# A change to a kernel

A Trainium2 kernel in Tile. Each change is traced through the code before it is run; then its result is given, and at the end why.

## The inputs

From the reference program:

~~~python
D_MODEL = 2048
BATCH = 1
SEQ = 512
DEPTH = 1
DEC_BATCH = 1
DEC_SEQ = 64
PAST_LEN = 128
CHUNK = 64
N_HEADS = 8
HEAD_DIM = 128
D_SB = N_HEADS * HEAD_DIM
POOL_WINDOWS = (2, 4, 8, 16)
N_POOL_GROUPS = len(POOL_WINDOWS)
D_POOL = 1024
POOL_GROUP = D_POOL // N_POOL_GROUPS
POOL_OUT = D_MODEL // N_POOL_GROUPS
POOL_PAST = max(POOL_WINDOWS) - 1
D_IN = 3 * D_SB + D_POOL + 2 * D_MODEL
D_FF = -(-8 * D_MODEL // (3 * 256)) * 256
DN_ALPHA = (2 * DEPTH) ** 0.25
DN_BETA = (8 * DEPTH) ** -0.25
Q_BLOCK = 128
LN_EPS = 1e-5
kernel_name = "stickbreak_pool_hybrid_stream_step"
_first_inputs = setup_inputs
_narrow_inputs = setup_inputs
~~~

## The kernel

This version passes the check below. Parts that the changes do not touch are left out, as marked.

~~~python
from contextlib import ExitStack
import concourse.bass as bass
import concourse.tile as tile
from concourse import bass_isa, mybir
from concourse._compat import with_exitstack
from concourse.masks import make_identity
F32 = mybir.dt.float32
F32R = mybir.dt.float32r
AF = mybir.ActivationFunctionType
OP = mybir.AluOpType
PSUM = bass.MemoryType.PSUM
P = 128
D = 2048
KT = 16
TP = 512
TS = 64
T = TP + TS
HS = (320, 256)
HOFF = (0, 320)
NH = 8
PAST = 128
DFF = 5632
NF = DFF // P
WINS = (2, 4, 8, 16)
ALPHA = 2.0 ** 0.25
EPS = 1e-5
QSCALE = 128.0 ** -0.5
def split3(ap, a):
    return ap.rearrange("p (a b) -> p a b", a=a)
@with_exitstack
def tile_trunk(ctx, tc, x_prompt, x_sample, c_prompt, c_sample, cache_k, cache_v, state_pool,
# ... lines 32 to 35 left out
    sb = ctx.enter_context(tc.tile_pool(name="sb", bufs=1))
    pp = ctx.enter_context(tc.tile_pool(name="pp", bufs=1, space=PSUM))
    dp = ctx.enter_context(tc.tile_pool(name="dp", bufs=1, space=bass.MemoryType.DRAM))
    ctx.enter_context(tc.manual_schedule())
    w_ada_v = w_ada[0].rearrange("(k p) n -> p k n", p=P)
    w_in_v = w_in[0].rearrange("(k p) n -> p k n", p=P)
# ... lines 42 to 46 left out
    XH = [None, None]
    XL = [[None] * 8, [None] * 8]
    def new_xh(hf, dt=F32R):
        XH[hf] = sb.tile([P, KT, HS[hf]], dt, name="xh", tag=f"xh{hf}")
        return XH[hf]
    def new_xl(hf, i, dt=F32R):
        XL[hf][i] = sb.tile([P, 2, HS[hf]], dt, name="xl", tag=f"xl{hf}_{i}")
        return XL[hf][i]
    def xl(hf, j):
        return XL[hf][j // 2][:, j % 2, :]
    RAW = [sb.tile([P, 2048], F32, name=f"raw{i}") for i in range(3)]
    HI = [sb.tile([P, 2048], F32R, name=f"hi{i}") for i in range(2)]
    LO = [sb.tile([P, 2048], F32R, name=f"lo{i}") for i in range(2)]
    def region(tag, shape, dt=F32):
        return sb.tile(shape, dt, name=tag, tag=tag)
    def f(ap):
        return ap.bitcast(F32)
    MM = [pp.tile([P, 1024], F32, name=f"mm{i}") for i in range(2)]
    AT = [pp.tile([P, 512], F32, name=f"at{i}") for i in range(4)]
    AXD = [dp.tile([P, KT, n], F32, name=f"axd{i}") for i, n in enumerate(HS)]
    ADAD = dp.tile([1, 2, 8192], F32, name="adad")
    ident = sb.tile([P, P], F32, name="ident")
    tri = sb.tile([P, P], F32, name="tri")
    ones = sb.tile([P, P], F32, name="ones")
    vt1 = sb.tile([P, P], F32, name="vt1")
    vt2 = sb.tile([P, 48], F32, name="vt2")
    stT = sb.tile([P, 8, 15], F32, name="stT")
    csil = sb.tile([P, 32], F32, name="csil")
    shsc = sb.tile([P, 2, KT, 2], F32, name="shsc")
    mods = sb.tile([P, 2, 64], F32, name="mods")
    small = sb.tile([P, 48], F32, name="small")
    icnt, nhalf, mv = small[:, 0:15], small[:, 15:16], small[:, 16:20]
    st6 = small[:, 20:44].rearrange("p (a b) -> p a b", a=4)
    c4 = sb.tile([P, 192], F32R, name="c4")
    misc = sb.tile([P, 3072], F32, name="misc")
    class Carve:
        def __init__(self, t, at=0):
            self.t, self.o = t, at
        def __call__(self, n):
            self.o += n
            assert self.o <= self.t.shape[1], self.o
            return self.t[:, self.o - n:self.o]
    def split(hi, lo, src, eng=None):
        nc.scalar.activation(hi, src, AF.Copy)
        (eng or nc.vector).tensor_tensor(lo, src, f(hi), op=OP.subtract)
    class Ring:
        def __init__(self, slots):
            self.slots, self.items, self.done, self.nl, self.nu = slots, [], [], 0, 0
        def add(self, ap):
            self.items.append(ap)
            self.done.append(False)
        def view(self, i):
            kk, cols = self.items[i].shape[1], self.items[i].shape[2]
            return split3(self.slots[i % len(self.slots)][:, :kk * cols], kk)
        def load(self):
            n = len(self.slots)
            while self.nl < len(self.items) and (self.nl < n or self.done[self.nl - n]):
                nc.sync.dma_start(self.view(self.nl), self.items[self.nl])
                self.nl += 1
        def release(self, i):
            self.done[i] = True
            self.load()
        def use(self):
            self.nu += 1
            return self.nu - 1
    class Weights(Ring):
        def __init__(self, slots, pairs, engs=(None,)):
            super().__init__(slots)
            self.ready, self.pairs, self.engs = [], pairs, engs
        def advance(self):
            if self.nu < len(self.items):
                i = self.use()
                raw = self.view(i)
                kk, n = raw.shape[1], raw.shape[1] * raw.shape[2]
                hi, lo = (split3(t[:, :n], kk) for t in self.pairs[i % len(self.pairs)])
                split(hi, lo, raw, nc.gpsimd if fill.bg and fill.bg[0][0] == "mod" else self.engs[i % len(self.engs)])
                self.release(i)
                self.ready.append((hi, lo))
        def take(self, ahead=True):
            depth = len(self.pairs) - 1 if ahead else 1
            while len(self.ready) < depth and self.nu < len(self.items):
                self.advance()
            b = self.ready.pop(0)
            if ahead:
                self.advance()
            return b
    PAIRS = [(HI[t][:, o:o + 1024], LO[t][:, o:o + 1024]) for t in range(2) for o in (0, 1024)]
    q = Weights([RAW[t][:, o:o + 1024] for t in range(2) for o in (0, 1024)], PAIRS)
    qa = Ring([RAW[2][:, 0:1024], RAW[2][:, 1024:2048]])
    class Fill:
        def __init__(self):
            self.n = 0
            self.todo = []
            self.slow = []
            self.bg = []
            self.credit = 0.0
            self.last = 0
            self.rate = 0.2
        def at(self, slot, fn):
            self.todo.append((self.n + slot, fn))
            self.todo.sort(key=lambda e: e[0])
        def tick(self):
            while self.todo and self.todo[0][0] <= self.n:
                self.todo.pop(0)[1]()
            for _ in range(2 if len(self.slow) > 17 else 1):
                if self.slow:
                    self.slow.pop(0)()
            self.step()
            self.n += 1
# ... lines 156 to 170 left out
        def flush_bg(self):
            while self.bg:
                self.bg.pop(0)[2]()
        def flush(self):
            while self.todo:
                self.todo.pop(0)[1]()
        def flush_slow(self):
            while self.slow:
                self.slow.pop(0)()
    fill = Fill()
    state = {"ps": 0}
    def next_ps():
        state["ps"] += 1
        return MM[state["ps"] % 2]
    def reg(ps, slot, hf, n=None):
        n = HS[hf] if n is None else n
        return ps[:, 512 - n:512] if slot == 0 else ps[:, 512:512 + n]
    def mm_steps(outs, wh, wl, col, ks, xk, xs, first=True, last=True):
        n = len(ks)
        for i, k in enumerate(ks):
            s, e = first and i == 0, last and i == n - 1
            cw = slice(col, col + P)
            for o, (xh, xl) in zip(outs, xs):
                nc.tensor.matmul(o, wh[:, k, cw], xh(xk + k), start=s, stop=False)
            for o, (xh, xl) in zip(outs, xs):
                nc.tensor.matmul(o, wh[:, k, cw], xl(xk + k), start=False, stop=False)
            for o, (xh, xl) in zip(outs, xs):
                nc.tensor.matmul(o, wl[:, k, cw], xh(xk + k), start=False, stop=e)
            fill.tick()
    def xsel(hf):
        return (lambda k: XH[hf][:, k, :], lambda k: xl(hf, k))
    XS = [xsel(0), xsel(1)]
    def k16(outs, xs):
        for b in range(2):
            mm_steps(outs, *q.take(), 0, range(8), 8 * b, xs, first=b == 0, last=b == 1)
    def full_tile(ps=None):
        ps = next_ps() if ps is None else ps
        ada_block()
        ada_block()
        k16([reg(ps, 0, 0), reg(ps, 1, 1)], XS)
        return ps[:, 192:768]
    def newton_rsqrt(out, var, n, tmp):
        v, y = tmp
        nc.vector.tensor_scalar_add(v, var, EPS)
        nc.scalar.preload_act_table_set("natural_log_exp_and_others")
        nc.scalar.activation(y, v, AF.Ln)
        nc.scalar.activation(out, y, AF.Exp, scale=-0.5)
        nc.vector.tensor_tensor(y, v, out, op=OP.mult)
        nc.vector.tensor_tensor(y, y, out, op=OP.mult)
        nc.vector.tensor_scalar(y, y, -0.5, 1.5, op0=OP.mult, op1=OP.add)
        nc.vector.tensor_tensor(out, out, y, op=OP.mult)
    def small_rstd(n):
        nc.vector.tensor_scalar_add(mv[:n, 2:3], mv[:n, 1:2], EPS)
        nc.gpsimd.tensor_tensor(mv[:n, 3:4], mv[:n, 2:3], nhalf[:n], op=OP.pow)
    late = {}
    for g in range(32):
        for kb in range(4):
            qa.add(w_ada_v[:, kb * 4:kb * 4 + 4, 4096 + 256 * g:4096 + 256 * g + 256])
    def ada_block():
        if qa.nu == len(qa.items):
            return
        i = qa.use()
        grp, kb = divmod(i, 4)
        raw = qa.view(i)
        acc = split3(late["acc"][grp % 2], 2)
        def madd(k, v):
            s = csil[:, v * 16 + kb * 4 + k:v * 16 + kb * 4 + k + 1]
            if kb == 0 and k == 0:
                nc.vector.tensor_scalar(acc[:, v, :], raw[:, k, :], s, None, op0=OP.mult)
            else:
                nc.vector.scalar_tensor_tensor(acc[:, v, :], raw[:, k, :], s, acc[:, v, :],
                                               op0=OP.mult, op1=OP.add)
            if k == 3 and v == 1:
                qa.release(i)
                if kb == 3:
                    nc.gpsimd.partition_all_reduce(late["red"], late["acc"][grp % 2], P, bass_isa.ReduceOp.add)
                    nc.gpsimd.dma_start(ADAD[:, :, 256 * grp:256 * grp + 256], split3(late["red"][0:1, :], 2)[0:1])
        fill.slow += [lambda k=k, v=v: madd(k, v) for k in range(4) for v in range(2)]
    def add16(v, c0):
        for b in range(2):
            q.add(v[:, 8 * b:8 * b + 8, c0:c0 + P])
    for h in range(1, NH):
        for part in range(3):
            add16(w_in_v, part * 1024 + h * P)
    gcols = {("A", j): 4096 + j * P for j in range(16)}
    gcols.update({("B", j): 6144 + j * P for j in range(16)})
    add16(w_in_v, gcols["B", 0])
    add16(w_in_v, gcols["A", 0])
    add16(w_in_v, gcols["B", 1])
    for hf in range(2):
        for j in range(16):
            q.add(w_sb_v[:, :, j * P:j * P + P])
    GATES = {0: [(1, "A")]}
    GATES.update({g: [(4 * g, "B"), (4 * g, "A")] for g in range(1, 4)})
    GDONE = {(0, "B"), (0, "A"), (1, "B")}
    for g in range(4):
        for c in range(2):
            add16(w_in_v, 3072 + (2 * g + c) * P)
        for j, t in GATES[g]:
            add16(w_in_v, gcols[t, j])
            GDONE.add((j, t))
        q.add(w_pool[0, g].rearrange("(k p) n -> p k n", p=P))
        for j in range(4 * g, 4 * g + 4):
            for t in "BA":
                if (j, t) not in GDONE:
                    add16(w_in_v, gcols[t, j])
    for hf in (1, 0):
        for j in range(16):
            add16(w_out_v, j * P)
    for hf in (1, 0):
# ... lines 281 to 285 left out
    for c in range(2, 11):
        for ft in range(4 * c, 4 * c + 4):
            add16(w_gate_v, ft * P)
            add16(w_up_v, ft * P)
        for hf in range(2 if c == 10 else 1):
            for b in range(8):
                q.add(w_down_v[:, 4 * c:4 * c + 4, b * 256:b * 256 + 256])
    xt0 = new_xh(0, F32).rearrange("p a b -> p (a b)")
    xt1 = new_xh(1, F32).rearrange("p a b -> p (a b)")
    xt2 = region("oc", [P, 5120])
    xtok = [xt0[:, 0:2048], xt0[:, 2048:4096], xt1[:, 0:2048], xt1[:, 2048:4096], xt2[:, 0:2048]]
    ntok = [128, 128, 128, 128, 64]
    cv = Carve(misc)
    t1, t2, t3, zz = cv(128), cv(128), cv(1024), cv(128)
    e4 = small[:, 44:46]
    cv.o = 0
    mu_r, rs_r = cv(576), cv(576)
    cv.o = 1408
    arow = cv(512)
    ut = [cv(576), cv(576)]
    wraw = xt2[:, 4096:4864]
    wsp = region("late", [P, 2, 768], F32R)
    nc.scalar.dma_start(t1[0:96, :], b_ada[0].rearrange("(a b) -> a b", b=P))
    nc.scalar.dma_start(t1[96:112, :], c_prompt[0].rearrange("(a b) -> a b", b=P))
    nc.scalar.dma_start(t1[112:128, :], c_sample[0].rearrange("(a b) -> a b", b=P))
    for i in range(4):
        nc.sync.dma_start(xtok[i], x_prompt[0, 128 * i:128 * i + 128, :])
    nc.sync.dma_start(xtok[4][0:64, :], x_sample[0])
    nc.scalar.dma_start(t2[0:16, :], pool_scale[0].rearrange("(a b) -> a b", b=P))
    nc.scalar.dma_start(t2[16:32, :], ln1_g[0].rearrange("(a b) -> a b", b=P))
    nc.scalar.dma_start(t2[32:48, :], ln1_b[0].rearrange("(a b) -> a b", b=P))
    nc.scalar.dma_start(t3[0:15, :], state_pool[0, 0])
    make_identity(nc, ident)
    nc.gpsimd.memset(ones, 1.0)
    nc.gpsimd.memset(nhalf, -0.5)
    nc.gpsimd.affine_select(out=tri, in_=ones, compare_op=OP.is_gt, fill=0.0, base=0,
                            pattern=[[-1, P]], channel_multiplier=1)
    nc.gpsimd.iota(icnt, pattern=[[1, 15]], base=1, channel_multiplier=0, allow_small_or_imprecise_dtypes=True)
    nc.vector.reciprocal(icnt, icnt)
    nc.gpsimd.memset(zz, 0.0)
    halves = [t[:, o:o + 1024] for t in (RAW[0], RAW[1], RAW[2], xt2[:, 2048:4096]) for o in (0, 1024)]
    q0 = Weights(halves, PAIRS,
                 (None, nc.gpsimd, None, nc.gpsimd, None, None, nc.gpsimd, None))
    for i in range(8):
        for part in range(2):
            for kb in range(4):
                c0 = part * 2048 + i * 256
                q0.add(w_ada_v[:, kb * 4:kb * 4 + 4, c0:c0 + 256])
    def load_w(i):
        v = wraw.rearrange("p (c k n) -> p c k n", c=3, k=2)
        for c in range(3):
            nc.sync.dma_start(v[:, c], w_in_v[:, 2 * i:2 * i + 2, 1024 * c:1024 * c + P])
    q0.load()
    nc.tensor.transpose(AT[3][:, 0:128], t1, ident)
    nc.vector.tensor_copy(vt1, AT[3][:, 0:128])
    nc.scalar.activation(csil, vt1[:, 96:128], AF.Silu)
    c4v = c4[:, 0:64].rearrange("p (k f) -> p f k", f=4)
    csv = split3(csil, 2)
    nc.scalar.activation(c4[:, 64:192], zz, AF.Copy)
    split(c4v[:, 0:2, :], c4v[:, 2:4, :], csv)
    nc.vector.tensor_tensor(e4[0:4, :], ident[0:4, 0:2], ident[0:4, 2:4], op=OP.add)
    axt0 = region("oa", [P, KT, 320])
    axt1 = [region(t, [P, 8, 256]) for t in ("ob0", "ob1")]
    def axt(hf, j, n, a, e):
        return axt0[:, j:j + n, a:e] if hf == 0 else axt1[j // 8][:, j % 8:j % 8 + n, a:e]
    bank = {"n": 0}
    def stats(i):
        n = ntok[i]
        xt = xtok[i][0:n]
        for s in range(4):
            nc.vector.bn_stats(st6[0:n, s, :], xt[:, s * 512:s * 512 + 512])
        nc.vector.bn_aggr(mv[0:n, 0:2], st6[0:n])
        small_rstd(n)
    def xpose(i):
        n = ntok[i]
        t0 = 128 * i if i < 4 else TP
        for b in range(4):
            p = AT[bank["n"] % 4]
            bank["n"] += 1
            for jj in range(4):
                j = 4 * b + jj
                nc.tensor.transpose(p[:, jj * n:jj * n + n], xtok[i][0:n, j * P:j * P + P], ident[0:n, 0:n])
            pv = split3(p[:, 0:4 * n], 4)
            for hf in range(2):
                a, e = max(t0, HOFF[hf]), min(t0 + n, HOFF[hf] + HS[hf])
                if a < e:
                    nc.scalar.activation(axt(hf, 4 * b, 4, a - HOFF[hf], e - HOFF[hf]), pv[:, :, a - t0:e - t0],
                                         AF.Copy, scale=ALPHA)
        p = MM[i % 2]
        nc.tensor.matmul(p[:, 0:n], mv[0:n, 0:1].to_broadcast([n, P]), ident[0:n, 0:n], start=True, stop=True)
        nc.tensor.matmul(p[:, 512:512 + n], mv[0:n, 3:4].to_broadcast([n, P]), ident[0:n, 0:n], start=True, stop=True)
        nc.vector.tensor_scalar(mu_r[:, t0:t0 + n], p[:, 0:n], ALPHA, None, op0=OP.mult)
        nc.vector.tensor_scalar(rs_r[:, t0:t0 + n], p[:, 512:512 + n], 1.0 / ALPHA, None, op0=OP.mult)
    for i in range(5):
        stats(i)
        if i == 0:
            nc.tensor.transpose(AT[3][:, 128:176], t2[0:48, :], ident[0:48, 0:48])
            nc.vector.tensor_copy(vt2, AT[3][:, 128:176])
            for c in range(8):
                nc.tensor.transpose(AT[3][:, 256 + 15 * c:271 + 15 * c], t3[0:15, c * P:c * P + P], ident[0:15, 0:15])
            nc.vector.tensor_copy(stT.rearrange("p a b -> p (a b)"), AT[3][:, 256:376])
        xpose(i)
    PS0 = [(reg(t, 0, 0), reg(t, 1, 1)) for t in MM] + [(AT[0][:, 192:512], AT[1][:, 0:256])]
    SEG = [[(0, 320, 0)], [(0, 192, 0), (192, 256, 1)]]
    def ada_minis(i):
        pm = AT[2 + i % 2][:, 0:8]
        for part in range(2):
            for jj in range(2):
                c = part * 4 + jj * 2
                nc.tensor.matmul(pm[:, c:c + 2], arow[0:4, part * 256 + jj * P:part * 256 + jj * P + P],
                                 e4[0:4, :], start=True, stop=True)
        pv = pm.rearrange("p (s j v) -> p s j v", s=2, j=2)
        for part in range(2):
            b = vt1[:, part * 16 + 2 * i:part * 16 + 2 * i + 2][:, :, None].to_broadcast([P, 2, 2])
            nc.vector.scalar_tensor_tensor(shsc[:, part, 2 * i:2 * i + 2, :], pv[:, part], float(part), b,
                                           op0=OP.add, op1=OP.add)
    def center_x(j):
        for hf in range(2):
            o = HOFF[hf]
            nc.gpsimd.tensor_tensor(ut[j % 2][:, o:o + HS[hf]], axt(hf, j, 1, 0, HS[hf])[:, 0, :],
                                    mu_r[:, o:o + HS[hf]], op=OP.subtract)
    def make_u(i):
        pieces = []
        def scale(j):
            t = ut[j % 2]
            for hf in range(2):
                for a, e, v in SEG[hf]:
                    o = HOFF[hf]
                    nc.vector.scalar_tensor_tensor(t[:, o + a:o + e], t[:, o + a:o + e], shsc[:, 1, j, v:v + 1],
                                                   rs_r[:, o + a:o + e], op0=OP.mult, op1=OP.mult)
                    nc.scalar.activation(XH[hf][:, j, a:e], t[:, o + a:o + e], AF.Identity, bias=shsc[:, 0, j, v:v + 1])
        def low(j):
            t = ut[j % 2]
            for hf in range(2):
                for a, e, v in SEG[hf]:
                    o = HOFF[hf]
                    nc.vector.scalar_tensor_tensor(xl(hf, j)[:, a:e], t[:, o + a:o + e], shsc[:, 0, j, v:v + 1],
                                                   f(XH[hf][:, j, a:e]), op0=OP.add, op1=OP.subtract)
        for hf in range(2):
            if i == 0:
                new_xh(hf)
            new_xl(hf, i)
        return [lambda: scale(2 * i), lambda: scale(2 * i + 1), lambda: low(2 * i), lambda: low(2 * i + 1)]
    def split_w(i):
        split(wsp[:, 0], wsp[:, 1], wraw)
    def prog(i, c, k):
        w = [wsp[:, s].rearrange("p (c k n) -> p c k n", c=3, k=2)[:, c] for s in range(2)]
        mm_steps(PS0[c], w[0], w[1], 0, [k], 2 * i, XS,
                 first=i + k == 0, last=i == 7 and k == 1)
    center_x(0)
    center_x(1)
    for i in range(10):
        ps = AT[2 + i % 2]
        u = []
        if 1 <= i <= 8:
            u = make_u(i - 1)
        for b in range(8):
            if i < 8:
                wh, wl = q0.take()
                part, kb = divmod(b, 4)
                for k in range(4):
                    kk = kb * 4 + k
                    o = ps[:, part * 256:part * 256 + 256]
                    nc.tensor.matmul(o, c4[:, 4 * kk:4 * kk + P], wh[:, k, :], start=kk == 0, stop=False)
                    nc.tensor.matmul(o, c4[:, 4 * kk:4 * kk + P], wl[:, k, :], start=False, stop=kk == 15)
            if i == 0 and b == 2:
                load_w(0)
            if 1 <= i <= 8:
                if b == 0:
                    nc.vector.tensor_copy(arow[0:4, :], AT[2 + (i - 1) % 2][0:4, :])
                if b == 1:
                    ada_minis(i - 1)
                if 2 <= b < 6:
                    u[b - 2]()
                if 4 <= b < 6 and i < 8:
                    center_x(2 * i + b - 4)
            if i >= 2 and b >= 2:
                prog(i - 2, (b - 2) // 2, b % 2)
        if i == 7:
            qa.load()
            q.load()
        if 1 <= i <= 8:
            split_w(i - 1)
            if i < 8:
                load_w(i)
    nc.sync.dma_start(AXD[0], axt0)
    for i in range(2):
        nc.sync.dma_start(AXD[1][:, 8 * i:8 * i + 8, :], axt1[i])
    lt = Carve(region("late", [P, 1536]))
    late["acc"], late["red"] = [lt(512), lt(512)], lt(512)
    nc.scalar.preload_act_table_set("natural_log_exp_and_others")
    o0 = region("oa", [P, 2, 8, 320], F32R)
    o1 = [region(t, [P, 8, 256], F32R) for t in ("ob0", "ob1")]
    ohl = [(o0[:, 0], o0[:, 1]), (o1[0], o1[1])]
    oc = Carve(region("oc", [P, 5120]))
    qT, kT, vT, bA, bB = oc(576), oc(640), oc(640), oc(1408), oc(1408)
    cv = Carve(misc)
    v_tok, k_tok, ckT = cv(640), cv(640), cv(128)
    CK = [cv(128), cv(128)]
    CV = [cv(128), cv(128)]
    cv.o = 0
    sigA = [None, cv(576)]
    cv.o = 640
    sigB = [None, cv(576)]
    y3 = cv(576)
    cv.o = 1920
    sigA[0], sigB[0] = cv(576), cv(576)
    nc.gpsimd.memset(kT[:, 576:640], 0.0)
    nc.gpsimd.memset(vT[:, 576:640], 0.0)
    def load_cache(h):
        nc.gpsimd.dma_start(CK[h % 2], cache_k[0, 0, h])
        nc.gpsimd.dma_start(CV[h % 2], cache_v[0, 0, h])
    CB = [(0, 512), (512, 448), (960, 448)]
    BLK = [(0, 0, 0), (1, 512, 128), (2, 960, 256), (2, 1216, 384)]
    POFF = [0, 512, 960, 1216]
    PBANK = [(0, 0), (1, 0), (2, 0), (2, 256)]
    PASTC, NEWC = 896, 1344
    def bankof(c):
        b = 0 if c < 512 else (1 if c < 960 else 2)
        return b, c - (0, 512, 960)[b]
    def psl(c, n):
        b, o = bankof(c)
        return AT[b][:, o:o + n]
    def attention(h):
        def f_tp1():
            p = AT[3]
            nc.tensor.transpose(p[:, 0:128], CK[h % 2], ident)
            nc.tensor.transpose(p[:, 128:256], kT[:, 512:640], ident)
            nc.tensor.transpose(p[:, 256:384], vT[:, 512:640], ident)
            nc.scalar.activation(ckT, p[:, 0:128], AF.Copy)
            nc.scalar.activation(k_tok[:, 512:640], p[:, 128:256], AF.Copy)
            nc.scalar.activation(v_tok[:, 512:640], p[:, 256:384], AF.Copy)
        def f_tpv():
            p = AT[2]
            for b in range(4):
                nc.tensor.transpose(p[:, b * P:b * P + P], vT[:, b * P:b * P + P], ident)
            nc.scalar.activation(v_tok[:, 0:512], p, AF.Copy)
            nc.gpsimd.dma_start(v_prompt[0, 0, h].rearrange("(b p) d -> p b d", p=P), split3(v_tok[:, 0:512], 4))
            nc.gpsimd.dma_start(v_sample[0, 0, h], v_tok[0:64, 512:640])
        def f_tpk():
            p = AT[3]
            for b in range(4):
                nc.tensor.transpose(p[:, b * P:b * P + P], kT[:, b * P:b * P + P], ident)
            nc.scalar.activation(k_tok[:, 0:512], p, AF.Copy)
            nc.gpsimd.dma_start(k_prompt[0, 0, h].rearrange("(b p) d -> p b d", p=P), split3(k_tok[:, 0:512], 4))
            nc.gpsimd.dma_start(k_sample[0, 0, h], k_tok[0:64, 512:640])
        def f_z(b):
            nc.tensor.matmul(psl(POFF[b], TP - b * P), kT[:, b * P:b * P + P], qT[:, b * P:TP], start=True, stop=True)
        def f_zs():
            nc.tensor.matmul(psl(NEWC, 64), kT[:, 512:640], qT[:, TP:T], start=True, stop=True)
            nc.tensor.matmul(psl(PASTC, 64), ckT, qT[:, TP:T], start=True, stop=True)
# ... lines 537 to 550 left out
        def f_s(b):
            n = TP - b * P
            o = psl(POFF[b], n)
            for b2 in range(b, 4):
                nc.tensor.matmul(o[:, (b2 - b) * P:n], tri if b2 == b else ones, bA[:, POFF[b2]:POFF[b2] + TP - b2 * P],
                                 start=b2 == b, stop=b2 == 3)
        def f_ss():
            nc.tensor.matmul(psl(NEWC, 64), tri, bA[:, NEWC:NEWC + 64], start=True, stop=True)
            nc.tensor.matmul(psl(PASTC, 64), tri, bA[:, PASTC:PASTC + 64], start=True, stop=False)
            nc.tensor.matmul(psl(PASTC, 64), ones, bA[:, NEWC:NEWC + 64], start=False, stop=True)
        def f_w():
            for i, (c, n) in enumerate(CB):
                nc.vector.tensor_tensor(bB[:, c:c + n], bB[:, c:c + n], AT[i][:, 0:n], op=OP.subtract)
            nc.scalar.activation(bB, bB, AF.Exp)
        def f_av():
            for b in range(4):
                nc.tensor.matmul(AT[0][:, b * P:TP], v_tok[:, b * P:b * P + P], bB[:, POFF[b]:POFF[b] + TP - b * P],
                                 start=b == 0, stop=b == 3)
            nc.tensor.matmul(AT[1][:, 0:64], CV[h % 2], bB[:, PASTC:PASTC + 64], start=True, stop=False)
            nc.tensor.matmul(AT[1][:, 0:64], v_tok[:, 512:640], bB[:, NEWC:NEWC + 64], start=False, stop=True)
            for hf, a, n, src in ((0, 0, 320, AT[0][:, 0:320]), (1, 0, 192, AT[0][:, 320:512]),
                                  (1, 192, 64, AT[1][:, 0:64])):
                split(ohl[hf][0][:, h, a:a + n], ohl[hf][1][:, h, a:a + n], src)
        fill.at(1, f_tp1)
        fill.at(1, f_tpv)
        fill.at(3, lambda: f_z(0))
        fill.at(4, lambda: f_z(1))
        fill.at(6, f_tpk)
        fill.at(7, lambda: f_z(2))
        fill.at(7, lambda: f_z(3))
        fill.at(8, f_zs)
        fill.at(8, f_el)
        for i, b in enumerate((0, 1, 2, 3)):
            fill.at(30 + i, lambda b=b: f_s(b))
        fill.at(34, f_ss)
        fill.at(34, f_w)
        fill.at(45, f_av)
        if h + 2 < NH:
            fill.at(47, lambda: load_cache(h + 2))
    load_cache(0)
    load_cache(1)
    for h in range(NH):
        for c, (dst, scale) in enumerate(((qT, QSCALE), (kT[:, 0:576], 1.0), (vT[:, 0:576], 1.0))):
            if h or c < 2:
                ps = full_tile() if h else MM[c][:, 192:768]
                nc.scalar.activation(dst, ps, AF.Copy, scale=scale)
            else:
                nc.scalar.activation(dst[:, 0:320], PS0[2][0], AF.Copy)
                nc.scalar.activation(dst[:, 320:576], PS0[2][1], AF.Copy)
        attention(h)
    ps = full_tile()
    nc.scalar.activation(sigB[0], ps, AF.Copy)
    ps = full_tile()
    nc.scalar.activation(sigA[0], ps, AF.Copy)
    ps = full_tile()
    nc.scalar.activation(sigB[1], ps, AF.Copy)
    MV = [None, None]
    osel = [(lambda k, hf=hf: ohl[hf][0][:, k, :], lambda k, hf=hf: ohl[hf][1][:, k, :]) for hf in range(2)]
    for hf in range(2):
        n = HS[hf]
        def ya_evac(ps, j):
            if j == 0:
                MV[hf] = region("oc" if hf == 0 else "oa", [P, KT, n])
            nc.scalar.activation(MV[hf][:, j:j + 2, :].rearrange("p a b -> p (a b)"), ps[:, 512 - n:512 + n], AF.Copy)
        j0 = 0
        if hf == 0:
            blks = [q.take(False) for _ in range(4)]
            pss = [next_ps(), next_ps()]
            for j in range(4):
                mm_steps([reg(pss[j // 2], j % 2, hf)], *blks[j], 0, range(7), 0, [osel[hf]], last=False)
            fill.flush()
            for j in range(4):
                mm_steps([reg(pss[j // 2], j % 2, hf)], *blks[j], 0, range(7, 8), 0, [osel[hf]], first=False)
                if j < 3:
                    q.advance()
                if j % 2:
                    ya_evac(pss[j // 2], j - 1)
            j0 = 4
        for j in range(j0, 16, 2):
            ada_block()
            ps = next_ps()
            for s in range(2):
                mm_steps([reg(ps, s, hf)], *q.take(), 0, range(8), 0, [osel[hf]])
            ya_evac(ps, j)
    dhl = region("ob0", [P, 2, 2, 576], F32R)
    DH, DL = dhl[:, 0], dhl[:, 1]
    ob = Carve(region("ob1", [P, 2104]))
    pb, sw = ob(606), [ob(606), ob(606)]
    tail, pout = ob(30), ob(256)
    dsel = [(lambda k, hf=hf: DH[:, k, HOFF[hf]:HOFF[hf] + HS[hf]],
             lambda k, hf=hf: DL[:, k, HOFF[hf]:HOFF[hf] + HS[hf]]) for hf in range(2)]
    yts = [sw[0][:, 0:576], sw[1][:, 0:576], pb[:, 0:576], y3]
    nc.scalar.activation(sigB[0], sigB[0], AF.Sigmoid)
    nc.scalar.activation(sigA[0], sigA[0], AF.Sigmoid)
    nc.scalar.activation(sigB[1], sigB[1], AF.Sigmoid)
    def pool_channel(g, c, ps):
        win = WINS[g]
        ct = 2 * g + c
        nc.scalar.activation(pb[:, 15:527], ps[:, 0:512], AF.Copy)
        nc.scalar.activation(pb[:, 542:606], ps[:, 512:576], AF.Copy)
        nc.gpsimd.memset(pb[:, 0:15], 0.0)
        nc.vector.tensor_copy(pb[:, 527:542], stT[:, ct, :])
        nc.vector.tensor_copy(tail[:, 0:15], pb[:, 512:527])
        nc.vector.tensor_copy(tail[:, 15:30], pb[:, 591:606])
        s, w, i = pb, 1, 0
        while w < win:
# ... lines 657 to 661 left out
        nc.vector.scalar_tensor_tensor(d[:, 0:512], s[:, 15:527], 1.0 / win, pb[:, 15:527],
                                       op0=OP.mult, op1=OP.subtract)
        nc.vector.scalar_tensor_tensor(d[:, 512:576], s[:, 542:606], 1.0 / win, pb[:, 542:606],
                                       op0=OP.mult, op1=OP.subtract)
        nc.vector.tensor_tensor(s[:, 15:14 + win], s[:, 15:14 + win], icnt[:, 0:win - 1], op=OP.mult)
        nc.vector.tensor_tensor(d[:, 0:win - 1], s[:, 15:14 + win], pb[:, 15:14 + win], op=OP.subtract)
        split(DH[:, c, :], DL[:, c, :], d[:, 0:576])
        def outs():
            nc.tensor.transpose(AT[3][0:30, 0:128], tail, ident)
            po = pout[0:30, (ct % 2) * P:(ct % 2) * P + P]
            nc.vector.tensor_copy(po, AT[3][0:30, 0:128])
            nc.gpsimd.dma_start(pool_prompt[0, 0, :, ct * P:ct * P + P], po[0:15, :])
            nc.gpsimd.dma_start(pool_sample[0, 0, :, ct * P:ct * P + P], po[15:30, :])
        fill.at(6, outs)
    def gate(j, t):
        ps = full_tile()
        nc.scalar.activation((sigA if t == "A" else sigB)[j % 2], ps, AF.Sigmoid)
    mt = misc[:, 1792:1920]
    mb = small[:, 44:46]
    def make_mb():
        nc.vector.tensor_reduce(mb[:, 0:1], vt2[:, 32:48], axis=mybir.AxisListType.X, op=OP.add)
        nc.tensor.matmul(AT[2][:, 0:1], ones, mb[:, 0:1], start=True, stop=True)
        nc.vector.tensor_scalar(vt2[:, 32:48], vt2[:, 32:48], AT[2][:, 0:1], None, op0=OP.subtract)
        nc.vector.tensor_scalar(mb[:, 1:2], AT[2][:, 0:1], ALPHA, None, op0=OP.mult)
    def load_mods():
        nc.gpsimd.dma_start(mt, ADAD.rearrange("o v (t n) -> (o v t) n", n=P))
    def make_mods():
        nc.tensor.transpose(AT[0][:, 0:128], mt, ident)
        bb = vt1[:, 32:96][:, None, :].to_broadcast([P, 2, 64])
        nc.vector.tensor_tensor(mods, split3(AT[0][:, 0:128], 2), bb, op=OP.add)
        nc.vector.tensor_scalar_add(mods[:, :, 32:48], mods[:, :, 32:48], 1.0)
    nc.gpsimd.memset(ones, 1.0 / D)
    fill.at(12, make_mb)
    for g in range(4):
        for c in range(2):
            ps = full_tile()
            pool_channel(g, c, ps)
        for j, t in GATES[g]:
# ... lines 700 to 714 left out
        for jj in range(4):
            j = 4 * g + jj
            y = yts[jj]
            if g == 3 and jj == 2:
                fill.flush_slow()
                load_mods()
            if g == 3 and jj == 3:
                fill.at(8, make_mods)
            if (j, "B") not in GDONE:
                gate(j, "B")
            nc.gpsimd.tensor_tensor(y, y, sigB[j % 2], op=OP.mult)
            if (j, "A") not in GDONE:
                gate(j, "A")
            for hf in range(2):
                m = MV[hf][:, j, :]
                sl = slice(HOFF[hf], HOFF[hf] + HS[hf])
                nc.vector.tensor_tensor(m, m, sigA[j % 2][:, sl], op=OP.mult)
                (nc.vector if j >= 14 else nc.gpsimd).tensor_tensor(m, m, y[:, sl], op=OP.add)
    fill.flush()
    def modv(kind, j, v):
        c = {"g1": 0, "sh2": 16, "sc2": 32, "g2": 48}[kind] + j
        return mods[:, v, c:c + 1]
    cv = Carve(misc)
    axb = [cv(640), cv(640)]
    cv.o = 2048
    SR = [cv(320), cv(256)]
    s1_t = cv(320)
    cv.o = 1280
    nwt = [cv(320), cv(320)]
    lt = Carve(region("late", [P, 1536]))
    s2_t, rs_t, sqt = lt(320), lt(320), [lt(320), lt(320)] + nwt
    def load_ax(hf, j2):
        n = HS[hf]
        nc.gpsimd.dma_start(split3(axb[j2 % 2][:, 0:2 * n], 2), AXD[hf][:, 2 * j2:2 * j2 + 2, :])
    load_ax(1, 0)
    load_ax(1, 1)
    def split_m(hf, k4):
        nc.scalar.activation(XH[hf][:, k4:k4 + 4, :], MV[hf][:, k4:k4 + 4, :], AF.Copy)
        for k2 in (k4, k4 + 2):
            nc.vector.tensor_tensor(XL[hf][k2 // 2], MV[hf][:, k2:k2 + 2, :], f(XH[hf][:, k2:k2 + 2, :]),
                                    op=OP.subtract)
    for k4 in range(0, 16, 4):
        split_m(1, k4)
        fill.bg.append(("v", 1.6, lambda k4=k4: split_m(0, k4)))
    R0 = region("oa", [P, KT, 320])
    R1 = [region(t, [P, 8, 256]) for t in ("ob0", "ob1")]
    def res(hf, j):
        return R0[:, j, :] if hf == 0 else R1[j // 8][:, j % 8, :]
    def ln_chain(hf):
        n = HS[hf]
# ... lines 765 to 768 left out
        def pe(*pairs):
            def go():
                for src, dst in pairs:
                    nc.tensor.matmul(dst, ones, src, start=True, stop=True)
            steps.append(("pe", 0, go))
        def st(cost, f, kind="v"):
            steps.append((kind, cost, f))
        def acc(eng, s, j, t):
            if j == 0:
                eng.tensor_copy(s, t)
            else:
                eng.tensor_tensor(s, s, t, op=OP.add)
        def center(j):
            x, t = res(hf, j), sqt[j % 4][:, 0:n]
            nc.vector.tensor_tensor(x, x, mean, op=OP.subtract)
            nc.scalar.activation(t, x, AF.Square)
            acc(nc.gpsimd, s2, j, t)
        def affine(j):
            x, t = res(hf, j), sqt[j % 4][:, 0:n]
            nc.vector.scalar_tensor_tensor(x, x, vt2[:, 16 + j:17 + j], rs, op0=OP.mult, op1=OP.mult)
            nc.scalar.activation(x, x, AF.Identity, bias=vt2[:, 32 + j:33 + j])
            nc.scalar.activation(t, x, AF.Square)
            acc(nc.gpsimd, s2, j, t)
            if j:
                acc(nc.vector, s1, j - 1, res(hf, j - 1))
            if j == 15:
                acc(nc.vector, s1, j, x)
        def rstd2():
            t = sqt[0][:, 0:n]
            nc.scalar.activation(t, mean, AF.Square)
            nc.vector.tensor_tensor(t, var, t, op=OP.subtract)
            newton_rsqrt(rs, t, n, nw)
# ... lines 801 to 826 left out
    for hf in (1, 0):
# ... lines 828 to 849 left out
    def down_evac(hf, j, o):
        for a, e, v in SEG[hf]:
            x = res(hf, j)[:, a:e]
            nc.vector.scalar_tensor_tensor(x, o[:, a:e], modv("g2", j, v), x, op0=OP.mult, op1=OP.add)
    cv = Carve(misc)
    sgh = [cv(320), cv(320)]
    hth = [cv(320), cv(320)]
    cv = Carve(misc)
    sgf = [cv(576), cv(576)]
    htf = [cv(576), cv(576)]
    for hf in (1, 0):
# ... lines 861 to 881 left out
    def bcast(v):
        return bass.AP(tensor=v.tensor, offset=v.offset, ap=[[0, P], [1, D]])
# ... lines 884 to 905 left out
    ABANK = AT
    MBANK = [MM[i][:, 512 * s:512 * s + 512] for i in range(2) for s in range(2)]
# ... lines 908 to 949 left out
_INS = ['x_prompt', 'x_sample', 'c_prompt', 'c_sample', 'cache_k', 'cache_v', 'state_pool',
        'w_ada', 'b_ada', 'w_in', 'w_sb_out', 'w_pool', 'pool_scale', 'w_out', 'ln1_g', 'ln1_b',
        'w_gate', 'w_up', 'w_down', 'ln2_g', 'ln2_b']
_OUTS = [((1, 512, 2048), 'float32'), ((1, 64, 2048), 'float32'),
         ((1, 1, 8, 512, 128), 'float32'), ((1, 1, 8, 512, 128), 'float32'), ((1, 1, 15, 1024), 'float32'),
         ((1, 1, 8, 64, 128), 'float32'), ((1, 1, 8, 64, 128), 'float32'), ((1, 1, 15, 1024), 'float32')]
def kernel(**inputs):
# ... lines 957 to 963 left out
    for name in _INS:
        a = _np.ascontiguousarray(inputs[name])
        arrays[f"in_{name}_dram"] = a
        args.append(nc.dram_tensor(f"in_{name}_dram", a.shape, _mybir.dt.from_np(a.dtype), kind="ExternalInput").ap())
    for i, (shape, dtype) in enumerate(_OUTS):
        dt = _mybir.dt.from_np(_np.dtype(dtype))
        args.append(nc.dram_tensor(f"out_{i}_dram", shape, dt, kind="ExternalOutput").ap())
# ... lines 971 to 975 left out
~~~

## The check

Each version is built for the chip and then run in the instruction-level simulator with its race detector on. The run must end, and the outputs must be finite and agree with the reference within bounds. A version can fail by a data race, a semaphore race, a deadlock, NaN or inf, wrong values, a read of memory that it has not written, or a refusal by the build. The simulator fills memory that was never written with NaN and refuses most reads of bytes that still belong to an earlier tile. Tile gives a tile its slot at its first write; tiles of one tag take their slots in the order in which the code first writes them, while other ready work may be reordered; a deadlock over slots is found when the kernel is built.

## Change 1, to the kernel above

~~~diff
--- before.py
+++ after.py
@@ -66,8 +66,6 @@
     AXD = [dp.tile([P, KT, n], F32, name=f"axd{i}") for i, n in enumerate(HS)]
     ADAD = dp.tile([1, 2, 8192], F32, name="adad")
     ident = sb.tile([P, P], F32, name="ident")
-    tri = sb.tile([P, P], F32, name="tri")
-    ones = sb.tile([P, P], F32, name="ones")
     vt1 = sb.tile([P, P], F32, name="vt1")
     vt2 = sb.tile([P, 48], F32, name="vt2")
     stT = sb.tile([P, 8, 15], F32, name="stT")
@@ -77,8 +75,8 @@
     small = sb.tile([P, 48], F32, name="small")
     icnt, nhalf, mv = small[:, 0:15], small[:, 15:16], small[:, 16:20]
     st6 = small[:, 20:44].rearrange("p (a b) -> p a b", a=4)
-    c4 = sb.tile([P, 192], F32R, name="c4")
-    misc = sb.tile([P, 3072], F32, name="misc")
+    c4 = region("to", [P, 256], F32R)
+    misc = sb.tile([P, 2816], F32, name="misc")
     class Carve:
         def __init__(self, t, at=0):
             self.t, self.o = t, at
@@ -185,17 +183,17 @@
     def reg(ps, slot, hf, n=None):
         n = HS[hf] if n is None else n
         return ps[:, 512 - n:512] if slot == 0 else ps[:, 512:512 + n]
-    def mm_steps(outs, wh, wl, col, ks, xk, xs, first=True, last=True):
+    def mm_steps(outs, wh, wl, col, ks, xk, xs, first=True, last=True, join=(), hold=()):
         n = len(ks)
         for i, k in enumerate(ks):
             s, e = first and i == 0, last and i == n - 1
             cw = slice(col, col + P)
-            for o, (xh, xl) in zip(outs, xs):
-                nc.tensor.matmul(o, wh[:, k, cw], xh(xk + k), start=s, stop=False)
+            for u, (o, (xh, xl)) in enumerate(zip(outs, xs)):
+                nc.tensor.matmul(o, wh[:, k, cw], xh(xk + k), start=s and u not in join, stop=False)
             for o, (xh, xl) in zip(outs, xs):
                 nc.tensor.matmul(o, wh[:, k, cw], xl(xk + k), start=False, stop=False)
-            for o, (xh, xl) in zip(outs, xs):
-                nc.tensor.matmul(o, wl[:, k, cw], xh(xk + k), start=False, stop=e)
+            for u, (o, (xh, xl)) in enumerate(zip(outs, xs)):
+                nc.tensor.matmul(o, wl[:, k, cw], xh(xk + k), start=False, stop=e and u not in hold)
             fill.tick()
     def xsel(hf):
         return (lambda k: XH[hf][:, k, :], lambda k: xl(hf, k))
@@ -254,7 +252,6 @@
             add16(w_in_v, part * 1024 + h * P)
     gcols = {("A", j): 4096 + j * P for j in range(16)}
     gcols.update({("B", j): 6144 + j * P for j in range(16)})
-    add16(w_in_v, gcols["B", 0])
     add16(w_in_v, gcols["A", 0])
     add16(w_in_v, gcols["B", 1])
     for hf in range(2):
@@ -299,12 +296,11 @@
     t1, t2, t3, zz = cv(128), cv(128), cv(1024), cv(128)
     e4 = small[:, 44:46]
     cv.o = 0
-    mu_r, rs_r = cv(576), cv(576)
-    cv.o = 1408
-    arow = cv(512)
+    rs_r, arow = cv(576), cv(512)
+    cv.o = 1536
     ut = [cv(576), cv(576)]
-    wraw = xt2[:, 4096:4864]
-    wsp = region("late", [P, 2, 768], F32R)
+    wraw = xt2[:, 4096:5120]
+    wsp = region("late", [P, 2, 1024], F32R)
     nc.scalar.dma_start(t1[0:96, :], b_ada[0].rearrange("(a b) -> a b", b=P))
     nc.scalar.dma_start(t1[96:112, :], c_prompt[0].rearrange("(a b) -> a b", b=P))
     nc.scalar.dma_start(t1[112:128, :], c_sample[0].rearrange("(a b) -> a b", b=P))
@@ -316,25 +312,22 @@
     nc.scalar.dma_start(t2[32:48, :], ln1_b[0].rearrange("(a b) -> a b", b=P))
     nc.scalar.dma_start(t3[0:15, :], state_pool[0, 0])
     make_identity(nc, ident)
-    nc.gpsimd.memset(ones, 1.0)
     nc.gpsimd.memset(nhalf, -0.5)
-    nc.gpsimd.affine_select(out=tri, in_=ones, compare_op=OP.is_gt, fill=0.0, base=0,
-                            pattern=[[-1, P]], channel_multiplier=1)
     nc.gpsimd.iota(icnt, pattern=[[1, 15]], base=1, channel_multiplier=0, allow_small_or_imprecise_dtypes=True)
     nc.vector.reciprocal(icnt, icnt)
     nc.gpsimd.memset(zz, 0.0)
     halves = [t[:, o:o + 1024] for t in (RAW[0], RAW[1], RAW[2], xt2[:, 2048:4096]) for o in (0, 1024)]
     q0 = Weights(halves, PAIRS,
-                 (None, nc.gpsimd, None, nc.gpsimd, None, None, nc.gpsimd, None))
+                 (None, nc.gpsimd) * 4)
     for i in range(8):
         for part in range(2):
             for kb in range(4):
                 c0 = part * 2048 + i * 256
                 q0.add(w_ada_v[:, kb * 4:kb * 4 + 4, c0:c0 + 256])
     def load_w(i):
-        v = wraw.rearrange("p (c k n) -> p c k n", c=3, k=2)
-        for c in range(3):
-            nc.sync.dma_start(v[:, c], w_in_v[:, 2 * i:2 * i + 2, 1024 * c:1024 * c + P])
+        v = wraw.rearrange("p (c k n) -> p c k n", c=4, k=2)
+        for c, c0 in enumerate((0, 1024, 2048, gcols["B", 0])):
+            nc.sync.dma_start(v[:, c], w_in_v[:, 2 * i:2 * i + 2, c0:c0 + P])
     q0.load()
     nc.tensor.transpose(AT[3][:, 0:128], t1, ident)
     nc.vector.tensor_copy(vt1, AT[3][:, 0:128])
@@ -356,6 +349,7 @@
             nc.vector.bn_stats(st6[0:n, s, :], xt[:, s * 512:s * 512 + 512])
         nc.vector.bn_aggr(mv[0:n, 0:2], st6[0:n])
         small_rstd(n)
+        nc.gpsimd.tensor_scalar(xt, xt, mv[0:n, 0:1], None, op0=OP.subtract)
     def xpose(i):
         n = ntok[i]
         t0 = 128 * i if i < 4 else TP
@@ -372,9 +366,7 @@
                     nc.scalar.activation(axt(hf, 4 * b, 4, a - HOFF[hf], e - HOFF[hf]), pv[:, :, a - t0:e - t0],
                                          AF.Copy, scale=ALPHA)
         p = MM[i % 2]
-        nc.tensor.matmul(p[:, 0:n], mv[0:n, 0:1].to_broadcast([n, P]), ident[0:n, 0:n], start=True, stop=True)
         nc.tensor.matmul(p[:, 512:512 + n], mv[0:n, 3:4].to_broadcast([n, P]), ident[0:n, 0:n], start=True, stop=True)
-        nc.vector.tensor_scalar(mu_r[:, t0:t0 + n], p[:, 0:n], ALPHA, None, op0=OP.mult)
         nc.vector.tensor_scalar(rs_r[:, t0:t0 + n], p[:, 512:512 + n], 1.0 / ALPHA, None, op0=OP.mult)
     for i in range(5):
         stats(i)
@@ -385,8 +377,13 @@
                 nc.tensor.transpose(AT[3][:, 256 + 15 * c:271 + 15 * c], t3[0:15, c * P:c * P + P], ident[0:15, 0:15])
             nc.vector.tensor_copy(stT.rearrange("p a b -> p (a b)"), AT[3][:, 256:376])
         xpose(i)
-    PS0 = [(reg(t, 0, 0), reg(t, 1, 1)) for t in MM] + [(AT[0][:, 192:512], AT[1][:, 0:256])]
+        if i >= 2:
+            q0.advance()
+    PS0 = [(MM[0][:, 192:512], MM[0][:, 512:768]), (MM[1][:, 192:512], MM[0][:, 768:1024]),
+           (AT[0][:, 0:320], MM[1][:, 512:768]), (AT[1][:, 0:320], MM[1][:, 768:1024])]
     SEG = [[(0, 320, 0)], [(0, 192, 0), (192, 256, 1)]]
+    for t in MM:
+        nc.tensor.matmul(t[:, 512:1024], zz, zz[:, None, :].to_broadcast([P, 4, P]), start=True, stop=False)
     def ada_minis(i):
         pm = AT[2 + i % 2][:, 0:8]
         for part in range(2):
@@ -399,11 +396,6 @@
             b = vt1[:, part * 16 + 2 * i:part * 16 + 2 * i + 2][:, :, None].to_broadcast([P, 2, 2])
             nc.vector.scalar_tensor_tensor(shsc[:, part, 2 * i:2 * i + 2, :], pv[:, part], float(part), b,
                                            op0=OP.add, op1=OP.add)
-    def center_x(j):
-        for hf in range(2):
-            o = HOFF[hf]
-            nc.gpsimd.tensor_tensor(ut[j % 2][:, o:o + HS[hf]], axt(hf, j, 1, 0, HS[hf])[:, 0, :],
-                                    mu_r[:, o:o + HS[hf]], op=OP.subtract)
     def make_u(i):
         pieces = []
         def scale(j):
@@ -411,7 +403,7 @@
             for hf in range(2):
                 for a, e, v in SEG[hf]:
                     o = HOFF[hf]
-                    nc.vector.scalar_tensor_tensor(t[:, o + a:o + e], t[:, o + a:o + e], shsc[:, 1, j, v:v + 1],
+                    nc.vector.scalar_tensor_tensor(t[:, o + a:o + e], axt(hf, j, 1, a, e)[:, 0, :], shsc[:, 1, j, v:v + 1],
                                                    rs_r[:, o + a:o + e], op0=OP.mult, op1=OP.mult)
                     nc.scalar.activation(XH[hf][:, j, a:e], t[:, o + a:o + e], AF.Identity, bias=shsc[:, 0, j, v:v + 1])
         def low(j):
@@ -429,49 +421,61 @@
     def split_w(i):
         split(wsp[:, 0], wsp[:, 1], wraw)
     def prog(i, c, k):
-        w = [wsp[:, s].rearrange("p (c k n) -> p c k n", c=3, k=2)[:, c] for s in range(2)]
+        w = [wsp[:, s].rearrange("p (c k n) -> p c k n", c=4, k=2)[:, c] for s in range(2)]
         mm_steps(PS0[c], w[0], w[1], 0, [k], 2 * i, XS,
-                 first=i + k == 0, last=i == 7 and k == 1)
-    center_x(0)
-    center_x(1)
-    for i in range(10):
+                 first=i + k == 0, last=i == 7 and k == 1,
+                 join=(1,), hold=() if c % 2 else (1,))
+    def arow_copy(i):
+        nc.vector.tensor_copy(arow[0:4, :], AT[2 + i % 2][0:4, :])
+    PROG = [(c, k) for c in range(4) for k in range(2)]
+    for i in range(8):
         ps = AT[2 + i % 2]
-        u = []
-        if 1 <= i <= 8:
-            u = make_u(i - 1)
+        u = make_u(i - 1) if i else []
         for b in range(8):
-            if i < 8:
-                wh, wl = q0.take()
-                part, kb = divmod(b, 4)
-                for k in range(4):
-                    kk = kb * 4 + k
-                    o = ps[:, part * 256:part * 256 + 256]
-                    nc.tensor.matmul(o, c4[:, 4 * kk:4 * kk + P], wh[:, k, :], start=kk == 0, stop=False)
-                    nc.tensor.matmul(o, c4[:, 4 * kk:4 * kk + P], wl[:, k, :], start=False, stop=kk == 15)
+            wh, wl = q0.take()
+            part, kb = divmod(b, 4)
+            for k in range(4):
+                kk = kb * 4 + k
+                o = ps[:, part * 256:part * 256 + 256]
+                nc.tensor.matmul(o, c4[:, 4 * kk:4 * kk + P], wh[:, k, :], start=kk == 0, stop=False)
+                nc.tensor.matmul(o, c4[:, 4 * kk:4 * kk + P], wl[:, k, :], start=False, stop=kk == 15)
             if i == 0 and b == 2:
                 load_w(0)
-            if 1 <= i <= 8:
+            if i:
                 if b == 0:
-                    nc.vector.tensor_copy(arow[0:4, :], AT[2 + (i - 1) % 2][0:4, :])
-                if b == 1:
+                    arow_copy(i - 1)
+                if b == 2:
                     ada_minis(i - 1)
-                if 2 <= b < 6:
-                    u[b - 2]()
-                if 4 <= b < 6 and i < 8:
-                    center_x(2 * i + b - 4)
-            if i >= 2 and b >= 2:
-                prog(i - 2, (b - 2) // 2, b % 2)
-        if i == 7:
-            qa.load()
-            q.load()
-        if 1 <= i <= 8:
-            split_w(i - 1)
-            if i < 8:
-                load_w(i)
+                if 3 <= b < 7:
+                    u[b - 3]()
+                if b == 7:
+                    split_w(i - 1)
+                    load_w(i)
+            if i >= 2:
+                prog(i - 2, *PROG[b])
+    qa.load()
+    q.load()
+    arow_copy(7)
+    for b in range(2):
+        prog(6, *PROG[b])
+    ada_minis(7)
+    u = make_u(7)
+    for b in range(2, 8):
+        prog(6, *PROG[b])
+        if b < 6:
+            u[b - 2]()
+    split_w(7)
+    for c, k in PROG:
+        prog(7, c, k)
     nc.sync.dma_start(AXD[0], axt0)
     for i in range(2):
         nc.sync.dma_start(AXD[1][:, 8 * i:8 * i + 8, :], axt1[i])
-    lt = Carve(region("late", [P, 1536]))
+    to = region("to", [P, 256])
+    tri, ones = to[:, 0:P], to[:, P:2 * P]
+    nc.gpsimd.memset(ones, 1.0)
+    nc.gpsimd.affine_select(out=tri, in_=ones, compare_op=OP.is_gt, fill=0.0, base=0,
+                            pattern=[[-1, P]], channel_multiplier=1)
+    lt = Carve(region("late", [P, 2048]))
     late["acc"], late["red"] = [lt(512), lt(512)], lt(512)
     nc.scalar.preload_act_table_set("natural_log_exp_and_others")
     o0 = region("oa", [P, 2, 8, 320], F32R)
@@ -481,14 +485,14 @@
     qT, kT, vT, bA, bB = oc(576), oc(640), oc(640), oc(1408), oc(1408)
     cv = Carve(misc)
     v_tok, k_tok, ckT = cv(640), cv(640), cv(128)
+    CV = [cv(128), cv(128)]
     CK = [cv(128), cv(128)]
-    CV = [cv(128), cv(128)]
     cv.o = 0
     sigA = [None, cv(576)]
     cv.o = 640
     sigB = [None, cv(576)]
     y3 = cv(576)
-    cv.o = 1920
+    cv.o = 1664
     sigA[0], sigB[0] = cv(576), cv(576)
     nc.gpsimd.memset(kT[:, 576:640], 0.0)
     nc.gpsimd.memset(vT[:, 576:640], 0.0)
@@ -591,15 +595,15 @@
     load_cache(1)
     for h in range(NH):
         for c, (dst, scale) in enumerate(((qT, QSCALE), (kT[:, 0:576], 1.0), (vT[:, 0:576], 1.0))):
-            if h or c < 2:
-                ps = full_tile() if h else MM[c][:, 192:768]
-                nc.scalar.activation(dst, ps, AF.Copy, scale=scale)
+            if h:
+                nc.scalar.activation(dst, full_tile(), AF.Copy, scale=scale)
             else:
-                nc.scalar.activation(dst[:, 0:320], PS0[2][0], AF.Copy)
-                nc.scalar.activation(dst[:, 320:576], PS0[2][1], AF.Copy)
+                nc.scalar.activation(dst[:, 0:320], PS0[c][0], AF.Copy, scale=scale)
+                nc.scalar.activation(dst[:, 320:576], PS0[c][1], AF.Copy, scale=scale)
+                if c == 2:
+                    nc.vector.tensor_copy(sigB[0][:, 0:320], PS0[3][0])
+                    nc.vector.tensor_copy(sigB[0][:, 320:576], PS0[3][1])
         attention(h)
-    ps = full_tile()
-    nc.scalar.activation(sigB[0], ps, AF.Copy)
     ps = full_tile()
     nc.scalar.activation(sigA[0], ps, AF.Copy)
     ps = full_tile()
@@ -634,9 +638,9 @@
             ya_evac(ps, j)
     dhl = region("ob0", [P, 2, 2, 576], F32R)
     DH, DL = dhl[:, 0], dhl[:, 1]
-    ob = Carve(region("ob1", [P, 2104]))
+    ob = Carve(region("ob1", [P, 2048]))
     pb, sw = ob(606), [ob(606), ob(606)]
-    tail, pout = ob(30), ob(256)
+    tail, pout = lt(30), lt(256)
     dsel = [(lambda k, hf=hf: DH[:, k, HOFF[hf]:HOFF[hf] + HS[hf]],
              lambda k, hf=hf: DL[:, k, HOFF[hf]:HOFF[hf] + HS[hf]]) for hf in range(2)]
     yts = [sw[0][:, 0:576], sw[1][:, 0:576], pb[:, 0:576], y3]
@@ -676,7 +680,7 @@
     def gate(j, t):
         ps = full_tile()
         nc.scalar.activation((sigA if t == "A" else sigB)[j % 2], ps, AF.Sigmoid)
-    mt = misc[:, 1792:1920]
+    mt = lt(128)
     mb = small[:, 44:46]
     def make_mb():
         nc.vector.tensor_reduce(mb[:, 0:1], vt2[:, 32:48], axis=mybir.AxisListType.X, op=OP.add)
@@ -736,12 +740,12 @@
         return mods[:, v, c:c + 1]
     cv = Carve(misc)
     axb = [cv(640), cv(640)]
-    cv.o = 2048
+    cv.o = 1920
     SR = [cv(320), cv(256)]
     s1_t = cv(320)
     cv.o = 1280
     nwt = [cv(320), cv(320)]
-    lt = Carve(region("late", [P, 1536]))
+    lt = Carve(region("late", [P, 2048]))
     s2_t, rs_t, sqt = lt(320), lt(320), [lt(320), lt(320)] + nwt
     def load_ax(hf, j2):
         n = HS[hf]
~~~

### Trace

1. The diff in order.
- `tri` and `ones` lose their own tiles. `c4` becomes tag `to`, [P,256]. `misc` goes from 3072 to 2816 columns.
- `mm_steps` gains `join` and `hold`, which suppress `start` and `stop` for chosen outputs.
- Gate ("B",0) leaves the `q` ring, and one `full_tile` goes with it.
- `misc` is carved anew (`rs_r`, `arow`, `ut`). `wraw` and `wsp` grow to 1024 columns, and `load_w` fetches four column blocks.
- `stats` centres `xt` on gpsimd. `mu_r` and `center_x` go.
- `PS0` has four entries, with the `hf=1` halves paired in the second banks of `MM`. Two zero matmuls are added.
- The prologue loop is rewritten, with a tail after it.
- `tri` and `ones` are built later in tag `to`. `late` grows to 2048, `CV`/`CK` swap, `sigA[0]`/`sigB[0]` move, and `tail`, `pout`, `mt` move into `lt`.

2. Tag `to`. `c4` is written in 0:64 (split) and 64:192 (zeros). The last read is `c4[:, 60:188]`, so 192:256 is never read. The second `to` tile is first written by `nc.gpsimd.memset(ones, 1.0)`, after the last `c4` matmul in code order. The first use of `ones` or `tri` is in `f_s`, later. Closed.

3. Space. In bytes per partition:
- `xh` 36864, `xl` 36864, RAW 24576, HI and LO 32768: 131072.
- `oa` 20480, `ob0` 9216, `ob1` 8192, `oc` 20480: 189440.
- `late` 8192: 197632.
- `to` 1024, `ident` 512, `vt1` 512, `vt2` 192, `stT` 480, `csil` 128, `shsc` 256, `mods` 512, `small` 192, `misc` 11264: 212704.

The Trainium skill's SBUF page leaves about 208 KiB, or 212992. It fits, narrowly, among the printed tiles.

4. `misc` overlaps. `t1` is 0:128, `t2` 128:256, `t3` 256:1280, `zz` 1280:1408. `rs_r` 0:576 and `arow` 576:1088 are written after the transposes of `t1`, `t2` and `t3`. `ut` is 1536:2688. `zz` survives until the added zero matmuls.
Later, `CV` is 1408:1664, `CK` 1664:1920, `sigA[0]` 1664:2240 and `sigB[0]` 2240:2816. Does `sigA[0]` destroy `CK[1]` before head 7 reads it? `f_tp1` fires at slot 1, within the 16 ticks of the `full_tile` before the `sigA[0]` write. `CV`, read at slot 45, lies outside. Closed.

5. Centring. `axt` now holds ALPHA*(x-mu), and `scale` multiplies it by `rs_r` = rstd/ALPHA, as needed. The residual `AXD` is shifted by a constant per token. `center` in `ln_chain` subtracts a mean first, which removes that shift. gpsimd touches only SBUF here. Closed on the printed lines.

6. Shared banks. `MM[0][:,512:768]` (c=0) and `MM[0][:,768:1024]` (c=1) lie in one bank. Does one group's start erase the other's bits? The zero matmul covers all 512 columns with `start=True`, so it sets every bit over zeros. `join=(1,)` then keeps `start` off both groups. By the skill's PSUM page a matmul without `first_mm` adds where the bit is set. The `hf=0` outputs keep separate banks: `MM[0]` low, `MM[1]` low, `AT[0]`, `AT[1]`. For a missing `stop`, that page measures no effect. Closed.

7. `q0.advance()` runs at i=2,3,4, giving three ready pairs out of four. `take` keeps depth 3, then advances into the slot whose matmuls come earlier in code. Order follows the tile dependencies. Closed.

8. The prologue loop and `wsp`. `wsp` has one buffer. `split_w(m)` writes all of it from `wraw`, and `prog(m, c, k)` must read block m. First trips:
- i=0: `load_w(0)` at b=2.
- i=1, b=7: `split_w(0)`, `load_w(1)`. `wsp` holds block 0.
- i=2, b=0..6: `prog(0, *PROG[b])`, that is (0,0) to (3,0), on block 0. Correct.
- i=2, b=7: the body runs `if i:` first, and inside it `if b == 7: split_w(i - 1); load_w(i)`, so `split_w(1)` puts block 1 into `wsp`. Only afterwards comes `if i >= 2: prog(i - 2, *PROG[b])`, that is `prog(0, 3, 1)`.

Can this last call still see block 0? It reads `wsp[:, s]` as it stands after `split_w(1)` in program order. Tile orders the matmul behind that write as a read after write. So it multiplies row tile 3 of `w_in`, from block 1, by `XH` tile 0+1 = 1.

9. Middle trip i=4, b=7: `split_w(3)`, then `prog(2,3,1)`, where x tile 5 meets weight row tile 7. Last trip i=7, b=7: `split_w(6)`, then `prog(5,3,1)`, where x tile 11 meets weight row tile 13. The tail is right: all of `prog(6)` precedes `split_w(7)`, and `prog(7)` follows it. So six of the sixteen contraction tiles of c=3 (x tiles 1, 3, 5, 7, 9, 11) use weights two row tiles too far on. The other ten are right.

10. Where it goes. c=3 is `gcols["B", 0]`. `PS0[3]` is copied to `sigB[0]`, goes through Sigmoid, and multiplies `yts[0]` for j=0 in `y, sigB[j % 2]`. All weights read are written and finite, so the gate is finite and wrong for 128 channels over all 576 tokens. It then enters `MV[..][:,0,:]` and the `w_out` product, hence both main outputs. The wait is satisfied by the wrong block, so no race is reported.

11. The ADA count. Each `full_tile` issues two `ada_block`s, and 128 are needed before `load_mods`. Printed calls before it were 24+8+25 = 57 tiles, 114, plus 14 in the `ya` loop: 128. Now there are 56 tiles: 126. Would group 31 of `ADAD` be read unwritten? Lines 700 to 714 stand before that point in every group and are left out, so further `ada_block` calls there cannot be excluded. If there are none, two blocks come late and NaN would enter `mods` columns 62 and 63. This remains possible, not shown.

12. Remaining places. `ob1` needs 1818 of 2048 columns. `lt` reaches 1536+30+256+128 = 1950 of 2048. `f_av` of head 7 now falls in the first `ya` loop, which reads only heads 0 to 6, and `fill.flush()` precedes head 7. Closed.

13. Ranking. The overwritten `wsp` at b=7 holds on every schedule and follows wholly from printed lines, giving finite wrong gates. The short ADA count would show as an unwritten read or NaN, but rests on lines left out. The forecast is wrong values.

Verdict before the run: it gives wrong values (chance of passing: 4 in 100).

### Result

The version produced NaN or inf.

~~~text
NonfiniteError: adad_80 has 512 nan elements, 3.125%
~~~

## Trying a fix

Step 11: `adad_80` is `ADAD`, 2*8192 = 16384 elements; 512 (3.125%) are group 31, 2*256, unwritten since 126 of 128 blocks precede `load_mods`. The dropped `full_tile` must be replaced by two `ada_block` calls. Step 8's early `split_w` is mended too.

~~~diff
--- before.py
+++ after.py
@@ -449,9 +449,9 @@
                 if 3 <= b < 7:
                     u[b - 3]()
-                if b == 7:
-                    split_w(i - 1)
-                    load_w(i)
             if i >= 2:
                 prog(i - 2, *PROG[b])
+        if i:
+            split_w(i - 1)
+            load_w(i)
     qa.load()
     q.load()
@@ -621,4 +621,6 @@
             blks = [q.take(False) for _ in range(4)]
             pss = [next_ps(), next_ps()]
+            ada_block()
+            ada_block()
             for j in range(4):
                 mm_steps([reg(pss[j // 2], j % 2, hf)], *blks[j], 0, range(7), 0, [osel[hf]], last=False)
~~~

The count returns to 128 before `flush_slow` and `load_mods`, so group 31 is reduced and stored. The two blocks add 16 slow steps where 32 ticks had none, and no space. Moving `split_w` behind `prog(i - 2, 3, 1)` gives every c=3 step its own block. The left-out lines may still hide a fault, such as a use of the smaller `misc`, but both known faults are closed. Chance of passing: 85 in 100.

The patched version gave wrong values.

~~~text
output 0 (1, 512, 2048): relative error 2.497e-01 (under 2e-2 is asked for); farthest at (0, 7, 1365): -12.761923789978027 for 1.1453735828399658
output 1 (1, 64, 2048): relative error 4.132e-01 (under 2e-2 is asked for); farthest at (0, 8, 613): -8.697117805480957 for 5.497292518615723
output 2 (1, 1, 8, 512, 128): relative error 7.313e-07 (under 2e-2 is asked for); farthest at (0, 0, 0, 11, 37): 1.239766001701355 for 1.2397606372833252
output 3 (1, 1, 8, 512, 128): relative error 7.278e-07 (under 2e-2 is asked for); farthest at (0, 0, 1, 204, 112): 3.0829217433929443 for 3.082925319671631
output 4 (1, 1, 15, 1024): relative error 7.420e-07 (under 2e-2 is asked for); farthest at (0, 0, 3, 796): -1.565846562385559 for -1.5658507347106934
output 5 (1, 1, 8, 64, 128): relative error 7.249e-07 (under 2e-2 is asked for); farthest at (0, 0, 1, 48, 99): 4.570401191711426 for 4.570405960083008
[cut]
~~~

### A second try, on top of the first

The missing group of `ADAD` is no longer reported, so the first fault is gone and one that it hid now shows. The six sound outputs cover keys, values and pool states, all upstream of the gates; only outputs 0 and 1 are far off. In `misc`, `sigB[1]` is 640:1216 and `y3` 1216:1792. The change moved `cv.o` from 1920 to 1664, so `sigA[0]` is 1664:2240 and shares 1664:1792 with `y3`. These are tokens 448 to 575 of `yts[3]` and tokens 0 to 127 of the gate; each write destroys the other. Step 4 missed this pair. Five vectors of 576 need 2880 columns of 2816, so `y3` must leave `misc`. Tag `oa` holds 5120 columns, while `MV[1]` fills 4096 of them over the same lifetime.

~~~diff
--- before.py
+++ after.py
@@ -492,5 +492,4 @@
     cv.o = 640
     sigB = [None, cv(576)]
-    y3 = cv(576)
     cv.o = 1664
     sigA[0], sigB[0] = cv(576), cv(576)
@@ -615,5 +614,6 @@
         def ya_evac(ps, j):
             if j == 0:
-                MV[hf] = region("oc" if hf == 0 else "oa", [P, KT, n])
+                state["mv"] = region("oc" if hf == 0 else "oa", [P, 5120])
+                MV[hf] = split3(state["mv"][:, 0:KT * n], KT)
             nc.scalar.activation(MV[hf][:, j:j + 2, :].rearrange("p a b -> p (a b)"), ps[:, 512 - n:512 + n], AF.Copy)
         j0 = 0
@@ -646,4 +646,5 @@
     dsel = [(lambda k, hf=hf: DH[:, k, HOFF[hf]:HOFF[hf] + HS[hf]],
              lambda k, hf=hf: DL[:, k, HOFF[hf]:HOFF[hf] + HS[hf]]) for hf in range(2)]
+    y3 = state["mv"][:, 4096:4672]
     yts = [sw[0][:, 0:576], sw[1][:, 0:576], pb[:, 0:576], y3]
     nc.scalar.activation(sigB[0], sigB[0], AF.Sigmoid)
~~~

After the ya loop `state["mv"]` is the `oa` tile; `y3` takes 4096:4672, beyond the 16*256 columns of `MV[1]` and within 5120, so no tag grows. Its last use precedes the first write of `R0`. `sigA[0]` then shares bytes with nothing live. The remaining risk is in the left-out lines, where `SR[1]` now meets `htf[1]` at 2240:2304, likely after its last use. Chance of passing: 88 in 100.

The patched version passed the check.

The pass confirms that the overlap of `y3` with `sigA[0]` was left; the `split_w` move was never tested alone, and nothing ran on a chip. The patches cure both shown faults and keep the change. "The six sound outputs": the message shows four, 2 to 5. "`y3` must leave `misc`" holds only at 2816 columns. `SR[1]` and the writes of `yts[3]` rest on left-out lines.

## Why change 1 failed

The deciding rule is the code's own arithmetic: `fill.flush_slow()` drains queued pieces but cannot issue blocks that were never requested. Before the change, the calls ahead of `load_mods()` came to exactly the length of `qa`, and that alone protected the read. The next `full_tile`, in `gate(j, "B")` for j = 14, requests the missing blocks after `load_mods()`. The NaN fill only makes this visible. A chip would be harmed too (not run): the load precedes the write in program order, so `mods` columns 62 and 63 come from whatever that DRAM held.

The second fault follows from another rule. Two slices of one tile share bytes, and Tile keeps their accesses in program order without keeping the older value. The "A" gate for j = 4g + 2 writes `sigA[0]` before j = 4g + 3 reads `yts[3]`. Before the change, `cv.o = 1920` put `sigA[0]` beyond the end of `y3` at 1792.

The trace in hindsight. Step 11 reached the cause of the NaN. Step 13 then ranked it below the `wsp` fault, since it rests "on lines left out". The unchecked assumption was that further `ada_block` calls might exist. The printed counts of the passing kernel came to exactly 128, the length of `qa`, which strongly indicated that none did and that the change had no margin at all.

Step 13 also did not weigh which fault is met first. Wrong gate values show only when outputs are compared, while an unwritten DRAM group is caught earlier, in `ADAD` itself.

Steps 8 to 10 stand as code reading. No message reports that fault and no run isolates it, because the first try mended it together with the block count. The patched version keeps `split_w(i - 1)` and `load_w(i)` after the loop over `b`.

Step 4 left `y3` out of its list, so its "Closed" was wrong. The second run shows wrong values in outputs 0 and 1 with the other two faults mended, and the patched version passes once `y3` is moved alone. The forecast of wrong values was thus true of the change, but the check met the unwritten group first.

To carry over. When a change removes a compute call that also advances a background queue, recount the queue's advances up to the point where its result is read. If the old count equalled the queue length exactly, treat any loss as a missing write. When a change moves a carve offset, list every slice of that tile with its lifetime, those that the diff leaves in place included.
